# A change to a kernel

A Trainium2 kernel in Tile. Each change is traced through the code before it is run; then its result is given, and at the end why.

## The inputs

From the reference program:

~~~python
D_MODEL = 1024
BATCH = 1
SEQ = 1024
DEPTH = 1
GDN_HEADS = 4
GDN_HEAD_DIM = 128
GDN_WIDTH = GDN_HEADS * GDN_HEAD_DIM
CONV_WIDTH = 4
CHUNK = 64
SWA_HEADS = 8
SWA_HEAD_DIM = 64
SWA_WIDTH = SWA_HEADS * SWA_HEAD_DIM
DILATED_PATTERNS = ((128, 1), (512, 4), (2048, 16))
NUM_BUCKETS = 32
MAX_DISTANCE = 2048
MIX_WIDTH = GDN_WIDTH + SWA_WIDTH
IN_SIZES = (GDN_WIDTH, GDN_WIDTH, GDN_WIDTH, GDN_WIDTH, GDN_HEADS, GDN_HEADS,
            SWA_WIDTH, SWA_WIDTH, SWA_WIDTH)
IN_COLS = sum(IN_SIZES)
D_FF = ((-(-8 * D_MODEL // 3)) + 255) // 256 * 256
RMS_EPS = 1e-6
kernel_name = 'hybrid_gdn_dilated_swa_block'
_drawn_inputs = setup_inputs
def setup_inputs(seed: int = 0) -> dict:
    key = jax.random.key(seed)
    ks = jax.random.split(key, 16)
    f32 = jnp.float32
    nrm = lambda k_, shape, scale: jax.random.normal(k_, shape, f32) * scale
    dt = jnp.exp(jax.random.uniform(ks[4], (DEPTH, GDN_HEADS), f32, math.log(1e-3), math.log(1e-1)))
    return {
        'x': nrm(ks[0], (BATCH, SEQ, D_MODEL), 1.0),
        'w_in': nrm(ks[1], (DEPTH, D_MODEL, IN_COLS), D_MODEL ** -0.5),
        'conv_w': nrm(ks[2], (DEPTH, CONV_WIDTH, 3 * GDN_WIDTH), CONV_WIDTH ** -0.5),
        'a_log': jnp.log(jax.random.uniform(ks[3], (DEPTH, GDN_HEADS), f32, 1.0, 16.0)),
        'dt_bias': dt + jnp.log(-jnp.expm1(-dt)),
        'onorm_g': 1.0 + nrm(ks[5], (DEPTH, GDN_HEAD_DIM), 0.1),
        'rel_bias': nrm(ks[6], (NUM_BUCKETS, SWA_HEADS), 0.2),
        'w_out': nrm(ks[7], (DEPTH, MIX_WIDTH, D_MODEL), MIX_WIDTH ** -0.5),
        'g_mix_pre': 1.0 + nrm(ks[8], (DEPTH, D_MODEL), 0.1),
        'g_mix_post': 1.0 + nrm(ks[9], (DEPTH, D_MODEL), 0.1),
        'w_gate': nrm(ks[10], (DEPTH, D_MODEL, D_FF), D_MODEL ** -0.5),
        'w_up': nrm(ks[11], (DEPTH, D_MODEL, D_FF), D_MODEL ** -0.5),
        'w_down': nrm(ks[12], (DEPTH, D_FF, D_MODEL), D_FF ** -0.5),
        'g_ffn_pre': 1.0 + nrm(ks[13], (DEPTH, D_MODEL), 0.1),
        'g_ffn_post': 1.0 + nrm(ks[14], (DEPTH, D_MODEL), 0.1),
    }
def setup_inputs(seed=0):
    import zlib
    import numpy as np
    out = dict(_drawn_inputs(seed))
    spreads = {}
    factors = {}
    for name, (base, spread) in spreads.items():
        noise = np.random.default_rng([zlib.crc32(name.encode()), seed]).standard_normal(out[name].shape)
        drawn = base * np.exp(spread * noise) if base else spread * noise
        out[name] = __import__('jax').numpy.asarray(drawn.astype(out[name].dtype))
    for name, factor in factors.items():
        out[name] = (out[name] * factor).astype(out[name].dtype)
    return out
~~~

## The kernel

This version passes the check below. Parts that the changes do not touch are left out, as marked.

~~~python
import heapq
import math
from contextlib import ExitStack
import numpy as np
import concourse.bass as bass
import concourse.tile as tile
from concourse import mybir
from concourse._compat import with_exitstack
F32 = mybir.dt.float32
F32R = mybir.dt.float32r
BF16 = mybir.dt.bfloat16
AF = mybir.ActivationFunctionType
# ... lines 13 to 17 left out
P = 128
S = 1024
D = 1024
NT = S // P
KT = D // P
GH = 4
# ... lines 24 to 52 left out
ORDER = "k0,q0,bv0,k1,q1,k2,q2,k3,q3,bq0,bv1,bk0,v0,v1,v2,v3,bq1,bk1,bq2,bk2,bq3,bk3,gate0,gate1,gate2,gate3"
# ... lines 54 to 150 left out
class Event:
    def __init__(self):
        self.set = False
    def fire(self):
        self.set = True
# ... lines 156 to 160 left out
        self.ops = ops
# ... lines 162 to 169 left out
        self.alts, self.data = None, 0.0
# ... lines 171 to 177 left out
class Weaver:
# ... lines 179 to 181 left out
        self.wr, self.rd, self.ver, self.gone = {}, {}, {}, set()
# ... lines 183 to 196 left out
        ps, pn = dims[0]
# ... lines 198 to 220 left out
    def issue(self, op, start):
        op.fn(*op.args, **op.kw)
        if op.table not in (None, self.table):
            self.table, start = op.table, start + TABLE
        if op.port:
            start = max(start, self.port)
        end = start + op.cost
        if op.rows and op.rows != self.rows:
            self.rows, end = op.rows, end + SWITCH
        if op.port:
            self.port = end
        self.clock[op.eng] = end
        if op.dma:
            self.clock["D"] = max(self.clock["D"], end + 650.0) + op.move
            read, done, e = self.clock["D"] + 950.0, self.clock["D"] + 950.0, "D"
        else:
            read, done, e = end, end, op.eng
        for table, regs, t in ((self.rd, op.ins, read), (self.wr, op.outs, done)):
            for name, p, f in regs:
                assert name not in self.gone, name
                d = table.setdefault(name, {})
                o = d.get((p, f))
                d[p, f] = (t, e) if o is None or o[0] <= t else o
                self.ver[name] = self.ver.get(name, 0) + 1
    def spawn(self, gen, prio, slack=MARGIN, pace=0.0, eager=False):
        self.seq += 1
        s = Strand(gen, prio, self.seq, slack)
        s.pace, s.eager = pace, eager
        self.strands.append(s)
        self.fresh = True
        return s.done
# ... lines 252 to 289 left out
    def run(self, *until):
        while not all(e.set for e in until):
# ... lines 292 to 305 left out
            first = 1e30
            for s in live:
# ... lines 308 to 314 left out
                if v != s.ver:
                    s.ver = v
                    if isinstance(s.req, After):
                        own = [self.region(x) if s.req.part else (x.tensor.name, -1, -1) for x in s.req.aps]
                        s.data = max([t for n, q, f in own for (p, g), (t, _) in self.wr.get(n, {}).items() if p & q and f & g] + [0.0])
# ... lines 320 to 331 left out
                first = min(first, s.start)
            best = min((s for s in live if s.start == first), key=lambda s: s.prio)
# ... lines 334 to 338 left out
            best = min((s for s in same if s.start <= first), key=lambda s: (not s.safe, s.prio))
# ... lines 340 to 342 left out
            for op in best.req:
                start = max(start, self.clock[eng])
                self.issue(op, start)
# ... lines 346 to 348 left out
class Pool:
# ... lines 350 to 360 left out
    def closed(self):
        for n in self.names:
            for d in (self.w.rd, self.w.wr):
                self.w.edge[self.key] = max([self.w.edge.get(self.key, 0.0)] + [t for t, _ in d.pop(n, {}).values()])
    def ready(self, shape, dtype, name, tag=None, bufs=None):
# ... lines 366 to 368 left out
    def next_free(self, shape, dtype, name, tag=None, bufs=None):
# ... lines 370 to 373 left out
        return max([0.0] + [x for d in (self.w.rd, self.w.wr) for x, _ in d.get(h[-b], {}).values()])
# ... lines 375 to 378 left out
    def tile(self, shape, dtype, name, tag=None, bufs=None):
        kw = {"tag": tag or name}
        if bufs is not None:
            kw["bufs"] = bufs
        t = self.pool.tile(shape, dtype, name=name, **kw)
        b, h, w = bufs or self.bufs, self.tags.setdefault(tag or name, []), self.w
        base, n = self.base, t.tensor.name
        if len(h) >= b:
            o = h[-b]
            base = max([base] + [x for d in (w.rd, w.wr) for x, _ in d.get(o, {}).values()])
            w.gone.add(o)
        h.append(n)
        self.names.append(n)
        w.owner[n] = self
        w.rd[n] = {(-1, -1): (base, "")}
        return t
class Slots:
# ... lines 396 to 401 left out
    def ready(self, shape, dtype, name):
        return any(p.ready(shape, dtype, t, t, 1) for p, t in self.slots)
# ... lines 404 to 408 left out
    def tile(self, shape, dtype, name):
        p, t = min(((p, t) for p, t in self.slots if p.ready(shape, dtype, t, t, 1)),
                   key=lambda x: x[0].next_free(shape, dtype, x[1], x[1], 1))
        return p.tile(shape, dtype, name=name, tag=t, bufs=1)
# ... lines 413 to 423 left out
class Views:
    def __init__(self, w, tile):
        self.w = w
        self.views = [View(tile[:, i, :]) for i in range(tile.shape[1])]
    def slots(self):
        return [(self, i) for i in range(len(self.views))]
    def ready(self, shape, dtype, name, tag, bufs):
        return self.views[tag].free
    def next_free(self, shape, dtype, name, tag, bufs):
        n, _, f = self.w.region(self.views[tag].ap)
        return max(t for d in (self.w.rd, self.w.wr) for (_, g), (t, _) in d.get(n, {}).items() if f & g)
    def tile(self, shape, dtype, name, tag, bufs):
        self.views[tag].free = False
        return self.views[tag]
@with_exitstack
def block_kernel(ctx: ExitStack, tc: tile.TileContext, a, out):
    nc = tc.nc
    w = Weaver(nc)
    T, V, A, G, SY = (Engine(w, e, k) for e, k in (
        (nc.tensor, "PE"), (nc.vector, "V"), (nc.scalar, "A"), (nc.gpsimd, "G"), (nc.sync, "S")))
    ctx.enter_context(tc.manual_schedule(engines={ENG.PE, ENG.DVE, ENG.Activation, ENG.Pool, ENG.SP}))
    def mm(out, lhsT, rhs, start=True, stop=True):
        return T.matmul(out, lhsT, rhs, start=start, stop=stop)
    def tr(out, in_):
        return T.transpose(out, in_, ident[:])
    def mm3(ps, lh, ll, rh, rl, first, last):
        return [mm(ps, lh, rh, first, False), mm(ps, lh, rl, False, False), mm(ps, ll, rh, False, last)]
    def split(hi, lo, src, scale=None):
        if scale is None:
            yield Either(A.copy(hi, src), V.tensor_copy(hi, src), bias=BIAS)
            yield V.tensor_tensor(lo, src, hi.bitcast(F32), ALU.subtract)
        else:
            yield A.activation(hi, src, AF.Copy, scale=scale)
            yield V.scalar_tensor_tensor(lo, src, scale, hi.bitcast(F32), ALU.mult, ALU.subtract)
    def split_sb(hi, lo, src):
        yield Either(A.copy(hi, src), V.tensor_copy(hi, src), bias=BIAS)
        yield Either(*[e.tensor_tensor(lo, src, hi.bitcast(F32), ALU.subtract) for e in (V, G)])
    def pool(stack, name, bufs, space=None, side=None):
        return Pool(w, stack, tc, name, bufs, space, side)
    def issue(*ops):
        for op in ops:
            yield op
# ... lines 466 to 469 left out
    mhalf = pc.tile([P, 32], F32, name="mhalf")
    def rstd_from(pool, ss, scale, eps, tag, bufs=4, out=None):
        n = ss.shape[-1]
        m = pool.tile([P, n], F32, name=tag + "_m", bufs=bufs)
        yield V.tensor_scalar(m[:], ss, scale, eps, ALU.mult, ALU.add)
        r = pool.tile([P, n], F32, name=tag + "_r", bufs=bufs)[:] if out is None else out
        yield G.tensor_tensor(r, m[:], mhalf[:, :n], ALU.pow)
# ... lines 477 to 505 left out
    ev_r = [Event() for _ in range(NT)]
    ev_rb = [Event() for _ in range(2)]
    wp = pool(ctx, "wp", 1, side="right")
    rawS, wS, outS = Slots(wp, "wr", 4), Slots(wp, "w", 8), Slots(wp, "o", 4)
# ... lines 510 to 512 left out
    def h_of(k, t0, n):
        return (z[:, k % 4, t0 % 512:t0 % 512 + n] for z in hT[k // 4, t0 // 512])
    sh = ctx.enter_context(ExitStack())
    pj = pool(sh, "pj", 2, space=PSUM, side="right")
    order = [(x.rstrip("0123"), int(x[-1])) for x in ORDER.split(",")]
    base = {"q": 0, "k": 4, "v": 8, "gate": 12, "bq": 16, "bk": 20}
    def chunks(item):
        kind, i = item
        return [24 + 2 * i, 25 + 2 * i] if kind == "bv" else [base[kind] + i]
    loaded = {c: Event() for item in order for c in chunks(item)}
    wts = {}
    def load_w():
        yield SY.dma_start(gT[:], a["g_mix_pre_t"])
# ... lines 526 to 534 stand in the diff
                if not j:
                    wr = yield rawS.get([P, 4, P], F32, name="wr")
                    got[c].append(wr)
                yield SY.dma_start(got[c][i][:, j:j + 2, :], a["w_in"][c][:, k:k + 2, :])
# ... lines 539 to 554 stand in the diff
        for k in range(KT):
            yield from load_xt(k, 1)
        for t in range(4, NT):
            yield from load_x(t)
        ev_x.fire()
        for item in order[3:]:
            yield from load_item(item)
    def load_item(item):
        for c in chunks(item):
            z, evs = [], [[Event()] for _ in range(2)]
            for i in range(2):
                wr = yield rawS.get([P, 4, P], F32, name="wr")
                yield SY.dma_start(wr[:], a["w_in"][c][:, 4 * i:4 * i + 4, :])
                z.append(wr)
                evs[i][0].fire()
            w.spawn(prep_w(c, z, evs), 1)
    ev_x = Event()
    ev_wh = {(c, i): Event() for c in loaded for i in range(4)}
    def prep_w(c, raw, got):
        hi, lo = [], []
        for i in range(4):
            if c in (24, 25):
                z = yield wS.get([P, 2, WB], F32R, name="w")
            else:
                z = yield wS.get([P, 4, P], F32R, name="w")
            (lo if i % 2 else hi).append(z)
        wts[c] = hi, lo
        for i, (wh, wl) in enumerate(zip(hi, lo)):
            yield got[i][0]
            wr = raw[i]
            if c in (24, 25):
                k = 4 * (c - 24) + 2 * i
                yield After(wba[:])
                yield from split_sb(wh[:, :, 256:], wl[:, :, 256:], wba[:, k:k + 2, :])
                wh, wl, wx = wh[:, :, 0:256], wl[:, :, 0:256], wr[:].rearrange("p (k x) c -> p k (x c)", x=2)
            else:
# ... lines 591 to 599 stand in the diff
    def proj_first(hf, sinks):
        cs = chunks(order[0]) + chunks(order[1])
        ps = []
        for _ in cs:
            z = yield pj.get([P, 512], F32, name="pj")
            ps.append(z)
        vs = []
        if not hf:
            for t in range(4):
# ... lines 609 to 624 stand in the diff
                wS.put(*wts[c][0], *wts[c][1])
        evs = [w.spawn(sink(hf, z), 1) for sink, z in zip(sinks, ps)]
        for t, z in enumerate(vs):
            w.spawn(v_sink(0, t, v_rows(0, z), z), 1)
        return evs
    def proj_half(c, hf, sink):
        yield loaded[c]
        wh, wl = wts[c]
        ps = yield pj.get([P, 512], F32, name="pj")
        for k in range(KT):
            yield mm3(ps[:], wh[k // 4][:, k % 4, :], wl[k // 4][:, k % 4, :], *h_of(k, hf * 512, 512),
                      k == 0, k == KT - 1)
        if hf:
            wS.put(*wh, *wl)
        return w.spawn(sink(hf, ps), 1)
    def proj_qk(c0, m, ev):
        def sink(hf, ps):
            z = yield outS.get([P, 512], F32, name="bqk")
            f = rb[:, hf * 512:hf * 512 + 512]
            if c0 == 16:
                yield V.tensor_tensor(z[:].rearrange("p (i r j) -> p i r j", r=4, j=32), by_class(ps[:]), by_class(f), ALU.mult)
            else:
                yield V.tensor_tensor(z[:], ps[:], f, ALU.mult)
            pj.put(ps)
            c = (1 - hf if c0 == 16 else hf) * 512
            yield SY.dma_start((d_q if c0 == 16 else d_k)[m, :, c:c + 512], z[:])
            outS.put(z)
            ev[hf].fire()
        for hf in range(2):
# ... lines 654 to 664 stand in the diff
        return ops
    def v_sink(m, t, ps, bank):
        vs = yield outS.get([P, 4, 64], F32, name="vs")
        yield ev_r[t]
        r = rtok[:, t:t + 1]
        yield A.activation(vs[:], ps[:, 0:256].rearrange("p (h d) -> p h d", h=4), AF.Copy, scale=r)
        if not m:
            yield A.activation(bp[:, :, t], ps[:, 256:WB], AF.Copy, scale=r)
        (pj if m else pt).put(bank)
        yield SY.dma_start(d_v[t, :, 4 * m:4 * m + 4, :], vs[:])
        outS.put(vs)
        ev_v[m][t].fire()
    def proj_v(m, tiles=range(NT)):
        c0 = 24 + 2 * m
        yield loaded[c0]
        yield loaded[c0 + 1]
        for t in tiles:
            if m:
                bank = yield pj.get([P, 256], F32, name="pj")
            else:
# ... lines 685 to 691 stand in the diff
        if not m and tiles[-1] == NT - 1:
            w.spawn(beta_alpha(ev_v[0]), 2)
    def gate(*hs):
        def sink(h, hf, ps):
            z = yield gstS[h // 2, hf].get([P, 512], F32, name="gst")
            yield V.tensor_tensor(z[:], ps[:], rb[:, hf * 512:hf * 512 + 512], ALU.mult)
            pj.put(ps)
            gates.append((z, d_gt[h, :, hf * 512:hf * 512 + 512]))
            if not hf:
                first[h] = z
# ... lines 702 to 706 left out
        for hf in range(2):
# ... lines 708 to 712 left out
    gates, silued, silu, first = [], [], set(), {}
    ev_silu = Event()
    gstS = {}
    for i, x in enumerate((outS, rawS)):
        for hf in range(2):
# ... lines 718 to 720 left out
    def gate_silu(part):
        yield [A.activation(z[:], z[:], AF.Silu) for z, _ in part]
        for z, dst in part:
            silu.add(z.tensor.name)
        if len(first) == GH and all(z.tensor.name in silu for z in first.values()):
            ev_silu.fire()
        for z, dst in part:
            yield SY.dma_start(dst, z[:])
            if z not in first.values():
# ... lines 730 to 732 left out
    ev_q2, ev_k2 = ([[Event() for _ in range(2)] for _ in range(4)] for _ in range(2))
    ev_v = [[Event() for _ in range(NT)] for _ in range(2)]
    ev_xt = {(k, hf): Event() for k in range(KT) for hf in range(2)}
# ... lines 736 to 741 left out
    def const(name, shape, src):
        t = pl.tile(shape, F32, name=name)
# ... lines 744 to 772 left out
    def beta_alpha(evs):
        for e in evs:
            yield e
        eb = pl.tile([P, GH, NT], F32, name="eb")
        yield A.activation(eb[:], bp[:, 0:4, :], AF.Exp, scale=-1.0)
# ... lines 778 to 807 left out
        yield [mm(gp[:, 32 * i:32 * i + 32], m, gf)
               for i, m in enumerate((tri[:], trisw[:], tgt[:], halves[:, 0, :], halves[:, 1, :]))]
# ... lines 810 to 817 left out
    def bias_rev():
# ... lines 819 to 826 left out
        sls, pss = [slice(j * 384, (j + 1) * 384) for j in range(2)], []
# ... lines 828 to 830 left out
        yield [mm(ps[0:AH, 0:384], rb[:], oh[:, sl]) for ps, sl in zip(pss, sls)]
        for ps, sl in zip(pss, sls):
# ... lines 833 to 852 left out
    def tok_major(src, b, after):
        yield After(after)
        tp = yield pt.get([P, 4, P], F32, name="tp")
        yield [tr(tp[:, k, :], src(4 * b + k)) for k in range(4)]
        return tp
    def sumsq(tp, ss):
        sq = yield pk.get([P, 4, P], F32, name="sq4", bufs=1)
        yield A.activation(sq[:], tp[:], AF.Square)
# ... lines 861 to 863 left out
    ev_k, ev_q, ev_kq = ([Event() for _ in range(GH)] for _ in range(3))
    def post_k(h, raw, evs):
        for e in evs:
# ... lines 867 to 876 left out
        for b in range(2):
            sl = slice(4 * b, 4 * b + 4)
            tp = yield from tok_major(lambda k: ys[:, k * P:(k + 1) * P], b, ys[:])
            ss = pk.tile([P, 4], F32, name="ssk")
            yield from sumsq(tp, ss[:])
# ... lines 882 to 885 left out
            yield V.tensor_tensor(kn[:, sl, :], tp[:], f[:].unsqueeze(2).broadcast_to([P, 4, P]), ALU.mult)
            pt.put(tp)
# ... lines 888 to 893 left out
    def post_q(h, raw, evs):
        for e in evs:
# ... lines 896 to 904 left out
        for b in range(2):
            tp = yield from tok_major(lambda k: kq[:, k, 1:3, :], b, kq[:])
            yield from sumsq(tp, ssq[:, 4 * b:4 * b + 4])
            pt.put(tp)
# ... lines 909 to 914 left out
    ev_kk, ev_odd, kk_ops = [Event() for _ in range(GH)], [Event() for _ in range(GH)], []
    def intra(h):
# ... lines 917 to 940 left out
        for z, f in zip(dT, (nbeta, rk)):
# ... lines 942 to 949 left out
        kks, ops = [], []
        own, name = (pt, "tp") if h % 2 else (pm, "pm")
        for b in range(2):
            kk = yield own.get([P, 4, 2, 64], F32, name=name)
            kks.append(kk)
            for k in range(4):
                t = 4 * b + k
                ops += [mm(kk[0:64, k, :, :], kq[:, t, 0, :], kq[:, t, 0:2, :]),
                        mm(kk[64:128, k, :, :], kq[:, t, 3, :], turned(kq[:, t, 2:4, :]))]
        if h % 2:
            while not kk_ops:
                yield ev_kk[h - 1]
            yield kk_ops.pop() + ops
            ev_kk[h].fire()
        else:
            kk_ops.append(ops)
            ev_kk[h].fire()
            yield ev_kk[h + 1]
        for b, kk in enumerate(kks):
            sl = slice(4 * b, 4 * b + 4)
# ... lines 970 to 976 left out
    def post_v(h, raw, evs):
        for e in evs:
# ... lines 979 to 985 left out
        for b in range(2):
            tp = yield from tok_major(lambda k: ys[:, k * P:(k + 1) * P], b, ys[:])
            yield V.tensor_tensor(kn[:, 4 * b:4 * b + 4, :], tp[:],
                                  beta[:, h, 4 * b:4 * b + 4].unsqueeze(2).broadcast_to([P, 4, P]), ALU.mult)
            pt.put(tp)
# ... lines 991 to 993 left out
    def inverse(evs):
        for e in evs:
# ... lines 996 to 1007 left out
        yield mm(rp[:, 0:32], perm[:], rq[:].rearrange("p h t -> p (h t)"))
# ... lines 1009 to 1025 left out
        a21 = pv.tile([P, 32, 32], F32, name="a21", tag="tmp0")
        yield SY.dma_start(a21[:], d_a[:, :, 0:32])
# ... lines 1028 to 1034 left out
        gs = [pv.tile([P, 2, 4, P], F32, name="gs%d" % e, tag=tag) for e, tag in enumerate(("X", "tmp1"))]
        w.spawn(solve(a21, uz, B, gs), 3, MARGIN, PACE)
    ev_g_out = [Event() for _ in range(GH)]
    ev_gs = {(q, b): Event() for q in range(GH) for b in range(2)}
    def solve(a21, uz, B, gs):
        yield After(a21[:], uz[:], B[:])
        zps, ops = [], []
        for z in range(2):
            zp = yield pm.get([P, 16, 32], F32, name="pm")
            zps.append(zp)
            ops += [mm(zp[o:o + 32, u, :], a21[o + 32:o + 64, 16 * z + u, :], uz[o + 32:o + 64, 16 * z + u, :])
                    for u in range(16) for o in (0, 64)]
        yield ops
        zz = pv.tile([P, 32, 32], F32, name="zz", bufs=1)
        for z, zp in enumerate(zps):
# ... lines 1050 to 1054 left out
        t2s, ops = [], []
        for z in range(2):
            t2 = yield pm.get([P, 16, 32], F32, name="pm")
            t2s.append(t2)
            ops += [mm(t2[o + 32:o + 64, u, :], zz[o:o + 32, 16 * z + u, :], B[o:o + 32, 16 * z + u, 0:32])
                    for u in range(16) for o in (0, 64)]
        yield ops
        for z, t2 in enumerate(t2s):
# ... lines 1063 to 1066 left out
        for q0 in range(0, GH, 2):
            ggs, ops = [], []
            for q in (q0, q0 + 1):
                for b in range(2):
                    gg = yield (pt if q > q0 else pm).get([P, 4, 2, 64], F32, name="tp" if q > q0 else "pm")
                    ggs.append((q, b, gg))
                    for k in range(4):
                        u = q * 8 + b * 4 + k
                        for c in range(2):
                            o = c * 64
                            r = attnT[o:o + 64, u, :, :]
                            ops.append(mm(gg[o:o + 64, k, :, :], B[o:o + 64, u, :], turned(r) if c else r))
            yield ops
# ... lines 1080 to 1106 left out
    raw2 = [pk.tile([P, 3 + S], F32, name="raw") for _ in range(2)]
# ... lines 1108 to 1110 left out
    for z in raw2:
        w.spawn(issue(V.memset(z[:, 0:3], 0.0)), 0)
# ... lines 1113 to 1117 left out
    def main():
        fin = []
        pair = []
        for _ in range(2):
            raw = yield from new_raw()
            pair.append((raw, []))
        for hf in range(2):
            evs = yield from proj_first(hf, [raw_sink(raw, True) for raw, _ in pair])
            for (_, ev), e in zip(pair, evs):
# ... lines 1127 to 1129 left out
        for n, (kind, i) in enumerate(order):
# ... lines 1131 to 1153 left out
                if i < 2:
                    yield from gate(i)
                elif i == 2:
                    yield from gate(2, 3)
            else:
                yield from proj_qk(base[kind], i, (ev_q2 if kind == "bq" else ev_k2)[i])
    with ExitStack() as s0:
        px = pool(s0, "px", 1)
# ... lines 1162 to 1170 stand in the diff
            if hf and k > 1:
                yield ev_first
# ... lines 1173 to 1185 stand in the diff
            yield SY.dma_start(x[:], a["x"][t * P:(t + 1) * P, :])
            done_in.append(w.spawn(norm_in(t, x), 1, SPREAD))
        def norm_in(t, x):
            ss = px.tile([P, 1], F32, name="ss%d" % t)
            yield After(x[:])
            if t > 3:
                yield ev_v[0][3]
            yield A.activation(junk[:], x[:], AF.Square, accum_out=ss[:])
            px.put(x)
            m = px.tile([P, 1], F32, name="n0_m", bufs=4)
            yield V.tensor_scalar(m[:], ss[:], 1.0 / D, EPS, ALU.mult, ALU.add)
            yield G.tensor_tensor(rtok[:, t:t + 1], m[:], mhalf[:, 0:1], ALU.pow)
            ev_r[t].fire()
            if t % 4 == 3:
                for i in range(t - 3, t):
                    yield ev_r[i]
                yield After(rtok[:, t - 3:t + 1], ident[:])
                tp = yield pt.get([P, 4, P], F32, name="tp")
                yield [tr(tp[:, i, :], rtok[:, t - 3 + i:t - 2 + i].broadcast_to([P, P])) for i in range(4)]
                yield A.copy(rb[:, (t - 3) * P:(t + 1) * P], tp[:].rearrange("p k j -> p (k j)"))
# ... lines 1206 to 1212 stand in the diff
        ev_main = w.spawn(main(), 9)
        w.run(ev_x)
        w.run(*done_in, ev_v0)
    pv = pool(s1, "pv", 1)
    ev_pv.fire()
    w.spawn(bias_rev(), 4)
    w.run(ev_main_v, ev_bias, *ev_g_out)
    w.run(*ev_post)
# ... lines 1221 to 1229 left out
    ev_o = [Event() for _ in range(NT)]
    c_in = {}
    ev_c = [Event() for _ in range(NT)]
# ... lines 1233 to 1248 left out
    def chain():
        for t in range(NT):
# ... lines 1251 to 1254 left out
            for c in range(2):
                nat = slice(c * 64, c * 64 + 64)
                sw = slice(64 - c * 64, 128 - c * 64)
# ... lines 1258 to 1261 left out
                else:
                    p1 = yield cp.get([P, GH, P], F32, name="p1")
                    yield [mm(p1[:, h, :], kq[:, h, 2 * c:2 * c + 2, :], st[:, h, :]) for h in range(GH)]
# ... lines 1265 to 1270 left out
                yield [mm(p2[:, h, :], gg[:, h, :], R[:, h, :]) for h in range(GH)]
                if not end:
                    yield A.copy(vn[nat, :, :], p2[nat, :, :])
                    p3 = yield cp.get([P, GH, P], F32, name="p3", tag="p1")
                    yield [mm(p3[:, h, :], kd[:, h, :], vn[:, h, :]) for h in range(GH)]
# ... lines 1276 to 1287 left out
    def chain_o1(o, p1, sw, us):
        for h in range(GH):
            yield A.activation(o[sw, h, :], p1[sw, h, :], AF.Copy, scale=egsw[sw, us[h]:us[h] + 1])
        cp.put(p1)
    def chain_out(o, t):
# ... lines 1293 to 1302 left out
        tp = yield banks.get([P, GH, 2, 64], F32, name="otp")
        yield [tr(tp[:, h, :, :], o[:, h, :]) for h in range(GH)]
        ch.put(o)
        ot = yield ch.get([P, GH, 2, 64], F32, name="ot", bufs=1)
        for c in range(2):
            yield A.activation(ot[:, :, c, :], tp[:, :, 1 - c, :], AF.Copy, scale=onorm[:])
        banks.put(tp)
# ... lines 1310 to 1317 left out
    ev_att = [[Event() for _ in range(4)] for _ in range(PAIRS)]
    a_order = [(0, 0), (1, 0), (0, 1), (1, 1), (0, 2), (0, 3), (1, 2), (1, 3)]
    def pair_loads():
        kept = {}
        for z, m in a_order:
            c0 = (1 - z) * 512
            yield ev_q2[m][z]
            qs = yield at.get([P, 512], F32, name="qs")
            yield SY.dma_start(qs[:], d_q[m, :, c0:c0 + 512])
            yield ev_k2[m][z]
            if m not in kept:
                ks = yield at.get([P, S], F32, name="ks")
                kf = yield at.get([P, 768], F32, name="kf")
                yield SY.dma_start(ks[:, 0:512], d_k[m, :, 0:512])
                strip = yield at.get([P, 2, SW], F32, name="strip")
                yield SY.dma_start(strip[:], d_bias[2 * m:2 * m + 2].rearrange("h p s -> p h s"))
                kept[m] = ks, kf, strip
            else:
                ks, kf, strip = kept[m]
                yield SY.dma_start(ks[:, 512:], d_k[m, :, 512:])
            w.spawn(pair_prep(z, m, qs, ks, kf, strip, c0), 3)
    def pair_prep(z, m, qs, ks, kf, strip, c0):
        n, y = 512 - 256 * z, 256 - 256 * z
        x = ks[:, 512 * z:512 * z + n]
        yield After(x, late=LATE)
        yield A.copy(kf[:, y:y + n].rearrange("p (r x) -> p r x", r=4), x.rearrange("p (x r) -> p r x", r=4))
        yield After(qs[:], ks[:, 512 * z:512 * z + 512], strip[:], late=LATE)
        cur[z, m] = qs, ks, kf, strip, c0
# ... lines 1346 to 1366 left out
    def scores(z, m, I0, group, before, got):
        yield ev_ld[z, m]
        yield before
        qs, ks, kf, strip, c0 = cur[z, m]
# ... lines 1371 to 1376 left out
        ps = {}
        for I, e, wn, wf, _ in todo:
# ... lines 1379 to 1385 left out
        got.fire()
        ops = []
        rows = [slice(0, 64), slice(64, P)]
        for I in (I0, I0 + 1):
            q0 = (7 - I) * P - c0
            wn, wf = 2 * P if I else P, 0 if I < 2 else P if I < 6 else 2 * P
            step = 32 if wf else P
            for r in range(0, P, step):
                for e in range(2):
                    x, y = ps[I, e]
                    ops.append(mm(x[r:r + step, y:y + wn], qs[rows[e], q0 + r:q0 + r + step], ks[rows[e], (I + 1) * P - wn:(I + 1) * P]))
            if wf:
                for r in range(4):
                    c = 3 - r
                    own, other = (c * 64 if z else 256 + c * P) - c % 2 * 64, 256 + c * P
                    for e in range(2):
# ... lines 1402 to 1404 left out
                        ops.append(mm(ps[I, e][0][32 * r:32 * r + 32, wn:wn + wf], qs[rows[e], q0 + 32 * r:q0 + 32 * r + 32], x))
        yield ops
# ... lines 1407 to 1414 left out
    def soft(z, m, e, I, group, Sr, place, used, strip, wn, wf):
        bank, y0 = place
        ps = bank[:, y0:y0 + wn + wf]
# ... lines 1418 to 1426 left out
        for b, (x, y, bias) in enumerate(parts):
            o, p = (z_[:, x:y] if len(bias.ap) == 2 else z_[:, x:y].rearrange("p (b y) -> p b y", b=2) for z_ in (Sr, ps))
            yield V.tensor_tensor_reduce(out=o, in0=p, in1=bias, scale=-0.125, scalar=mx[:, 0:1] if b else 3.0e38,
# ... lines 1430 to 1446 left out
        tp = yield banks.get([P, 4, P], F32, name="tp")
# ... lines 1448 to 1458 left out
    def values(z, m, Xs):
# ... lines 1460 to 1478 left out
        tt = sub(tmp[:], [list(tmp[:].ap[0]), [P, 4], [-1, 4], [-4, 32]], 127)
# ... lines 1480 to 1488 left out
    def attention():
        turn, before = Event(), Event()
        turn.fire()
        before.fire()
        for z, m in a_order:
            group = {"n": 0, "turn": turn, ("ev", 0): Event(), ("ev", 1): Event()}
            turn = group["ev", 1]
            for i in (0, 2):
                got = Event()
# ... lines 1498 to 1522 left out
    def load_first(first):
        for k in range(4):
            wr = yield pr.get([P, 512], F32, name="wor", bufs=4)
# ... lines 1526 to 1528 left out
    def load_wo():
        raw = []
        for k in range(4):
            wr = yield pr.get([P, D], F32, **(dict(name="y3") if k < 2 else dict(name=("gpost", "gpre")[k - 2], bufs=1)))
# ... lines 1533 to 1535 left out
        first = []
# ... lines 1537 to 1543 left out
        for b in range(2):
            yield from wo_block(1, b)
            for k in range(4):
                if b:
                    wr = yield woS.get([P, 512], F32, name="wor")
                    yield SY.dma_start(wr[:], a["w_out"][4 + k][:, 512 * b:512 * b + 512])
                else:
                    wr = first[k]
# ... lines 1552 to 1573 left out
    def mix_load(t, part):
# ... lines 1575 to 1596 left out
        else:
            yield ev_silu
            yield After(x[:])
            for h in range(GH):
                yield Either(*[e.tensor_tensor(x[:, h, :], x[:, h, :], first[h][:, tl], ALU.mult) for e in (V, G)])
# ... lines 1602 to 1610 left out
        yield from split_sb(hi[:], lo[:], x[:])
# ... lines 1612 to 1614 left out
    def first_done():
        yield ev_gt
        outS.put(*first.values())
# ... lines 1618 to 1624 left out
    ev_tr = [Event() for _ in range(NT)]
# ... lines 1626 to 1628 left out
    def out_proj():
        for t in range(NT):
            evs, ys, ps = [], {1: Event()}, []
            parts = [(0, 0), (1, 0), (0, 1), (1, 1)] if t else [(0, 0), (0, 1), (1, 0), (1, 1)]
            for part, b in parts:
# ... lines 1634 to 1638 left out
                for k in range(4):
                    yield ev_wo[4 * part + k][b]
                    yield mm3(ps[b][:], mh[:, k, :], ml[:, k, :], *(z[:, k, :] for z in wo[part, b]),
# ... lines 1642 to 1646 left out
                if part:
                    evs.append(w.spawn(evacuate(ys, b, ps[b]), 0))
# ... lines 1649 to 1651 left out
            w.spawn(residual(t, ys, evs), 0 if t == NT - 1 else 2)
# ... lines 1653 to 1660 left out
    def residual(t, ys, evs):
        tl = slice(t * P, (t + 1) * P)
# ... lines 1663 to 1668 left out
        for e in evs:
# ... lines 1670 to 1677 left out
        for b in range(2):
            sl = slice(512 * b, 512 * b + 512)
# ... lines 1680 to 1685 left out
        for b in range(2):
            sl = slice(512 * b, 512 * b + 512)
# ... lines 1688 to 1690 left out
        for b in range(2):
# ... lines 1692 to 1694 left out
            tp = yield banks.get([P, 4, P], F32, name="tp3")
            yield [tr(tp[:, k, :], yt[:, (4 * b + k) * P:(4 * b + k + 1) * P]) for k in range(4)]
            if t < 4:
                x = yield h2S.get([P, 4, P], F32, name="h2s")
                yield A.copy(x[:], tp[:])
                yield SY.dma_start(d_h2[t, :, 4 * b:4 * b + 4, :], x[:])
                h2S.put(x)
            else:
                yield ev_h2
                x = yield h2["raw"].get([P, 4, P], F32, name="h2r")
                yield A.copy(x[:], tp[:])
                raw.append(x)
                if b:
                    hi, lo = (z[:, :, (t - 4) * P:(t - 3) * P] for z in h2["B22"])
                    yield from split(hi, lo, tp[:])
            banks.put(tp)
# ... lines 1711 to 1734 left out
    ev_low = [Event() for _ in range(4)]
    ev_T = Event()
    ev_rl, ev_comb = ([Event() for _ in range(4)] for _ in range(2))
# ... lines 1738 to 1745 left out
    def low(t):
        yield ev_tr[t]
        R = yield from reload(t)
        for x, nm in zip(R, ("B11", "B21")):
            hi, lo = (z[:, :, t * P:(t + 1) * P] for z in h2[nm])
            yield from split_sb(hi, lo, x[:])
# ... lines 1752 to 1763 left out
    def combine(t):
# ... lines 1765 to 1768 left out
        for dst, x, y in ((b11, b12, b11), (b12, b22, b12), (b22, b22, b11), (b21, b21, b22)):
            yield Either(*[e.tensor_tensor(dst[:], x[:], y[:], ALU.subtract) for e in (V, G)])
        for nm, x in (("T2", b22), ("T1", b11), ("T3", b12), ("T4", b21)):
            hi, lo = (z[:, :, t * P:(t + 1) * P] for z in h2[nm])
            yield from split_sb(hi, lo, x[:])
# ... lines 1774 to 1782 left out
    ev_blk = {(p, nm, x): Event() for p in range(NP) for nm in NM for x, _ in STEPS}
# ... lines 1784 to 1802 left out
    def grant_blocks():
        for p, (x, _) in work:
# ... lines 1805 to 1809 left out
    def prep_block(p, nm, key, x):
# ... lines 1811 to 1813 left out
        yield from split_sb(hi[:], lo[:], x[:])
        wblk[p, nm, key] = hi, lo
        ev_blk[p, nm, key].fire()
    def prep_pair(p, nm):
        def tt(out, x, y, op):
            return Either(*[e.tensor_tensor(out[:], x[:], y[:], op) for e in (V, G)])
        for i in range(2):
            for j in range(2):
                yield ev_raw[p, nm, i, j, "late"]
                if p >= NE and i == 0:
                    yield from prep_block(p, nm, ("A11", "A12")[j], wraw[p, nm, 0, j, "late"])
        a11, a12, a21, a22 = [wraw.pop((p, nm, i, j, "late")) for i in range(2) for j in range(2)]
# ... lines 1826 to 1834 stand in the diff
        sums.put(s1)
        for key, x in (("S3", a21), ("S4", a12), ("A22", a22)):
            yield from prep_block(p, nm, key, x)
            raws.put(x)
    def prep_early(nm):
        for p in range(NE):
            for j in range(2):
                yield ev_raw[p, nm, 0, j, "early"]
                x = wraw.pop((p, nm, 0, j, "early"))
# ... lines 1844 to 1854 left out
    def gate_up():
        zs, ev = {}, {}
        for n, (p, (x, y)) in enumerate(work):
            if n == 3:
                ev_pass[7].fire()
            if x == "A11":
                zs[p] = {nm: {} for nm in NM}
                ev[p] = {nm: {x: Event() for x in [x for x, _ in STEPS] + ["C11", "C12", "C21", "C22"]} for nm in NM}
# ... lines 1863 to 1867 left out
            for nm in NM:
# ... lines 1869 to 1873 left out
                wh, wl = wblk.pop((p, nm, x))
                bh, bl = h2[y]
                for k in range(4):
                    kk = slice(k * P, k * P + P)
                    yield mm3(ps[:], wh[:, kk], wl[:, kk], bh[:, k, :], bl[:, k, :], k == 0, k == 3)
                blks.put(wh, wl)
# ... lines 1880 to 1927 left out
    def hidden_sums(p, hs, done):
# ... lines 1929 to 1935 left out
        def tt(out, x, y, op):
            return Either(*[e.tensor_tensor(out[:], x[:], y[:], op) for e in (V, G)])
# ... lines 1938 to 1941 left out
        a11, a12, a21, a22 = (hs[key] for key in ("C11", "C21", "C12", "C22"))
# ... lines 1943 to 1946 left out
        yield tt(s1, a21, a22, ALU.add)
        yield from put("S1", s1, False)
        yield from put("A22", a22)
        yield tt(a21, a11, a21, ALU.subtract)
        yield from put("S3", a21)
        yield tt(a11, s1, a11, ALU.subtract)
        temps.put(s1)
        yield from put("S2", a11, False)
        yield tt(a12, a12, a11, ALU.subtract)
        temps.put(a11)
# ... lines 1957 to 1984 left out
    DSTEPS = (("A11", "B11", 1), ("S1", "T1", 5), ("S2", "T2", 6), ("S3", "T3", 7), ("A12", "B21", 2),
# ... lines 1986 to 1988 left out
    ev_db = {(j, x): Event() for j in range(NP) for x, _, _ in DSTEPS}
    ev_pd = Event()
    ev_acc = {(m, t): Event() for m in range(1, 8) for t in range(4)}
    ev_c = {(t, i): [Event() for _ in range(2)] for t in range(NT) for i in range(2)}
    ev_end = [Event(), Event()]
    ev_gl, ev_sums = Event(), Event()
    def load_down():
        for n, (x, y, _) in enumerate(DSTEPS):
# ... lines 1997 to 2010 left out
    def prep_a(ax, ap, key):
        ev_half[key] = Event()
        yield After(ax[:])
        yield from split_sb(ap[0][:], ap[1][:], ax[:])
        draw_a.put(ax)
        ev_half[key].fire()
    def prep_b(j, n, ap):
        x, y, _ = DSTEPS[n]
# ... lines 2019 to 2023 left out
        if y in sums:
            z, p, q = (r[k] for k in sums[y])
            yield After(p[:], q[:])
            yield Either(*[e.tensor_tensor(z[:], p[:], q[:], ALU.subtract) for e in (V, G)])
# ... lines 2028 to 2030 left out
        yield from split_sb(ap[2][:], ap[3][:], z[:])
# ... lines 2032 to 2037 left out
    def down():
        for x, y, m in DSTEPS:
            def part(j, t, i):
                ah, al, bh, bl = dw[j, x]
                c = slice(t * P, t * P + P)
                a, b = cols(m, t)[i]
                return mm3(ps[t, i][:, 0:b - a], ah[:, c], al[:, c], bh[:, a:b], bl[:, a:b], j == 0, j == NP - 1)
# ... lines 2045 to 2222 left out
~~~

## The check

Each version is built for the chip and then run in the instruction-level simulator with its race detector on. The run must end, and the outputs must be finite and agree with the reference within bounds. A version can fail by a data race, a semaphore race, a deadlock, NaN or inf, wrong values, a read of memory that it has not written, or a refusal by the build. The simulator fills memory that was never written with NaN and refuses most reads of bytes that still belong to an earlier tile. Tile gives a tile its slot at its first write; tiles of one tag take their slots in the order in which the code first writes them, while other ready work may be reordered; a deadlock over slots is found when the kernel is built.

## Change 1, to the kernel above

~~~diff
--- before.py
+++ after.py
@@ -526,9 +526,7 @@
         first = chunks(order[0]) + chunks(order[1])
         vs = chunks(order[2])
         got = {c: [] for c in first + vs}
-        evs = {c: [[Event() for _ in range(2)] for _ in range(2)] for c in first}
-        for c in vs:
-            evs[c] = [[Event()] for _ in range(2)]
+        evs = {c: [[Event() for _ in range(2)] for _ in range(2)] for c in first + vs}
         for k in range(0, KT, 2):
             i, j = k // 4, k % 4
             for n, c in enumerate(first):
@@ -539,16 +537,20 @@
                 evs[c][i][j // 2].fire()
                 if not k:
                     w.spawn(prep_w(c, got[c], evs[c]), 1)
-                yield from load_xt(k + n, 0)
+                if k and not n:
+                    yield from load_xt(k, 0)
             if not k:
                 yield SY.dma_start(wba[:], a["w_ba"])
             c = vs[i]
             wr = yield rawS.get([P, 4, P], F32, name="wr")
             got[c].append(wr)
-            yield SY.dma_start(wr[:], a["w_in"][c][:, 2 * j:2 * j + 4, :])
-            evs[c][j // 2][0].fire()
-            if not j:
-                w.spawn(prep_w(c, got[c], evs[c]), 1)
+            for n in range(2):
+                if n:
+                    yield from load_xt(k + 1, 0)
+                yield SY.dma_start(wr[:, 2 * n:2 * n + 2, :], a["w_in"][c][:, 2 * (j + n):2 * (j + n) + 2, :])
+                evs[c][j // 2][n].fire()
+                if not j and not n:
+                    w.spawn(prep_w(c, got[c], evs[c]), 1)
         yield SY.dma_start(ident[:], a["c_ident"])
         for t in range(4):
             yield from load_x(t)
@@ -591,9 +593,14 @@
                 wh, wl, wx = wh[:], wl[:], wr[:]
             for j, ev in enumerate(got[i]):
                 yield ev
-                x = (slice(None), slice(2 * j, 2 * j + 2) if len(got[i]) > 1 else slice(None))
+                n = wx.shape[1] // len(got[i])
+                x = (slice(None), slice(n * j, n * j + n))
                 yield After(wx[x], part=len(got[i]) > 1)
-                yield from split_sb(wh[x], wl[x], wx[x])
+                if c == chunks(order[0])[0] and not i and not j:
+                    yield V.tensor_copy(wh[x], wx[x])
+                    yield V.tensor_tensor(wl[x], wx[x], wh[x].bitcast(F32), ALU.subtract)
+                else:
+                    yield from split_sb(wh[x], wl[x], wx[x])
                 ev_wh[c, 2 * i + j].fire()
             rawS.put(wr)
         loaded[c].fire()
@@ -609,16 +616,27 @@
                 z = yield pt.get([P, 4, P], F32, name="tp")
                 vs.append(z)
         for k in range(KT):
-            for c, z in zip(cs, ps):
+            if vs and k < 2:
+                for c in cs:
+                    yield ev_wh[c, k // 2]
+                yield ev_xt[k, hf]
+                o0, o1 = (mm3(z[:], wh[0][:, k, :], wl[0][:, k, :], *h_of(k, 0, 512), k == 0, False)
+                          for z, (wh, wl) in zip(ps, (wts[c] for c in cs)))
+                yield [o0[0], o0[2], o1[0], o0[1], o1[1], o1[2]]
+            for c, z in zip(cs, ps) if not vs or k > 1 else ():
                 yield ev_wh[c, k // 2]
                 yield ev_xt[k, hf]
                 wh, wl = wts[c]
                 yield mm3(z[:], wh[k // 4][:, k % 4, :], wl[k // 4][:, k % 4, :], *h_of(k, hf * 512, 512),
                           k == 0, k == KT - 1)
-            if vs and k % 2:
-                yield ev_wh[24 + k // 4, k % 4 - 1]
-                for t, z in enumerate(vs):
-                    yield v_ops(0, t, v_rows(0, z), k - 1)
+            if vs:
+                yield ev_wh[24 + k // 4, k % 4]
+                ops = [v_ops(0, t, v_rows(0, z), [k]) for t, z in enumerate(vs)]
+                if k < 2:
+                    yield [op for o in ops for op in (o[0], o[2])] + [o[1] for o in ops]
+                else:
+                    for o in ops:
+                        yield o
         if hf:
             wS.slots = wS.slots[:8]
             for c in cs:
@@ -654,11 +672,11 @@
             yield from proj_half(c0 + m, hf, sink)
     def v_rows(m, bank):
         return bank if m else bank[:].rearrange("p k j -> p (k j)")[:, 0:WB]
-    def v_ops(m, t, ps, k0):
+    def v_ops(m, t, ps, ks):
         c0 = 24 + 2 * m
         ops = []
-        wh, wl = (z[k0 % 4 // 2] for z in wts[c0 + k0 // 4])
-        for k in (k0, k0 + 1):
+        for k in ks:
+            wh, wl = (z[k % 4 // 2] for z in wts[c0 + k // 4])
             h, l = (z[:, k % 2, :] if not m else z[:].rearrange("p (k x) c -> p k (x c)", x=2)[:, k % 2, :]
                     for z in (wh, wl))
             ops += mm3(ps[:], *h_of(k, t * P, P), h, l, k == 0, k == KT - 1)
@@ -685,7 +703,7 @@
                 bank = yield pt.get([P, 4, P], F32, name="tp")
             ps = v_rows(m, bank)
             for k0 in range(0, KT, 2):
-                yield v_ops(m, t, ps, k0)
+                yield v_ops(m, t, ps, (k0, k0 + 1))
                 if t == NT - 1:
                     wS.put(*(z[k0 % 4 // 2] for z in wts[c0 + k0 // 4]))
             w.spawn(v_sink(m, t, ps, bank), 1)
@@ -1162,9 +1180,9 @@
         gT = px.tile([P, KT], F32, name="gT")
         junk = px.tile([P, D], BF16, name="junk")
         done_in = []
-        def load_xt(k, hf):
+        def load_xt(k, hf, queue=SY):
             x = yield px.get([P, 512], F32, name="xT", bufs=6)
-            yield SY.dma_start(x[:], a["x_t"][k, :, hf * 512:hf * 512 + 512])
+            yield queue.dma_start(x[:], a["x_t"][k, :, hf * 512:hf * 512 + 512])
             done_in.append(w.spawn(prep_xt(k, hf, x), 1))
         def prep_xt(k, hf, x):
             yield After(x[:], gT[:])
@@ -1173,13 +1191,15 @@
             hi, lo = (z[:, k % 4, :] for z in hT[k // 4, hf])
             f = gT[:, k:k + 1]
             yield A.activation(hi, x[:], AF.Copy, scale=f)
+            if not k and not hf:
+                yield ev_wh[chunks(order[0])[0], 0]
             yield V.scalar_tensor_tensor(lo, x[:], f, hi.bitcast(F32), ALU.mult, ALU.subtract)
             px.put(x)
             ev_xt[k, hf].fire()
         def warm():
             tp = yield pt.get([P, 4, P], F32, name="tp")
             yield V.memset(junk[:, 0:512], 0.0)
-            yield [mm(tp[:].rearrange("p k j -> p (k j)"), junk[:, 0:P], junk[:, 0:512]) for _ in range(10)]
+            yield [mm(tp[:].rearrange("p k j -> p (k j)"), junk[:, 0:P], junk[:, 0:512]) for _ in range(7)]
             pt.put(tp)
         def load_x(t):
             x = yield px.get([P, D], F32, name="xn", bufs=3)
@@ -1206,7 +1226,10 @@
                 pt.put(tp)
                 ev_rb[t // 4].fire()
         w.spawn(issue(V.memset(mhalf[:], -0.5)), 0)
+        first_act = px.tile([P, 1], F32, name="first_act")
+        w.spawn(issue(A.activation(first_act[:], mhalf[:, 0:1], AF.Copy, scale=mhalf[:, 0:1])), 0)
         wS.more(px, "pw", 8)
+        w.spawn(load_xt(0, 0, A), 1)
         w.spawn(load_w(), 2)
         w.spawn(warm(), 0)
         w.spawn(load_consts(), 3)
@@ -1826,9 +1849,9 @@
         s1 = yield sums.get([P, 512], F32, name="s1")
         yield After(a21[:], a22[:])
         yield tt(s1, a21, a22, ALU.add)
-        yield tt(a21, a11, a21, ALU.subtract)
         yield tt(a11, s1, a11, ALU.subtract)
         yield from prep_block(p, nm, "S2", a11)
+        yield tt(a21, a22, a11, ALU.subtract)
         yield tt(a12, a12, a11, ALU.subtract)
         raws.put(a11)
         yield from prep_block(p, nm, "S1", s1)
~~~

### Trace

1. The hunks in order.
 - `load_w`: the value chunks 24 and 25 get two events per half. `load_xt(0, 0)` leaves the loop, and the value DMA is split in two (tag `wr`).
 - `prep_w`: the slice width becomes `wx.shape[1] // len(got[i])`. The first piece of chunk 4 goes to VectorE only.
 - `proj_first`: matmuls for k < 2 are reordered (two `pj` banks, four `tp` banks).
 - `v_ops` and `proj_v`: a list of k replaces `k0`.
 - `load_xt`: a queue argument. `prep_xt(0, 0)` waits on `ev_wh[4, 0]`. `warm`: 7 matmuls instead of 10.
 - Spawns: a new tile `first_act`, and `load_xt(0, 0, A)`.
 - `prep_pair`: S3 is computed as `a22 - a11`, after S2.

2. Coverage of the x loads. The old loop loaded k+n for k = 0, 2, 4, 6 and n = 0, 1. The new one loads k = 2, 4, 6 under `if k and not n`, k+1 = 1, 3, 5, 7 in the value loop, and 0 through the spawn. All eight `ev_xt[k, 0]` are fired, each once.

3. Value DMA indices. For j = 0 the source rows are 0:2 and 2:4; for j = 2 they are 4:6 and 6:8. The destination is `wr[:, 0:2]`, then `wr[:, 2:4]`. These are the bytes that `2 * j:2 * j + 4` carried. `evs[c][j // 2][n]` covers (0,0), (0,1), (1,0), (1,1). Can `raw[i]` be read too early? `prep_w` is spawned at j = 0 with one element in the list, but `yield got[i][0]` precedes `wr = raw[i]`, and the second append precedes the firing of `evs[c][1][0]`.

4. Widths in `prep_w`. For chunks 4 and 0, `wx` is [P, 4, P] with two events, so n = 2: slices 0:2 and 2:4. For 24 and 25, `wx` is [P, 2, 256], so n = 1: rows 0 and 1, which match the halves `wr[:, 0:2]` and `wr[:, 2:4]`. For `load_item`, one event gives n = 4, the full slice. `ev_wh[c, 2 * i + j]` is now fired for 0..3 on chunks 24 and 25. The beta/alpha columns 256: are split before the j loop, so event (24, 0) also covers them; `wba` is loaded before that `prep_w` is spawned.

5. Slots. `wr` has four: chunk 4, chunk 0 and chunk 24's first at k = 0, and chunk 24's second at k = 2. At k = 4 a fifth is needed. It can come from `rawS.put(wr)` of chunk 4 at i = 0, whose two events fired at k = 0 and k = 2, and `prep_w` waits on no matmul. The `w` tags: 8 + 8 = 16 against 4 chunks times 4 tiles. No cycle.

6. Does the new wait in `prep_xt(0, 0)` close a loop? It holds one of six `xT` slots until `ev_wh[4, 0]`. That event needs only chunk 4's first DMA, issued in `load_w` before any `load_xt` that could run out of slots, and two VectorE ops in `prep_w`. `prep_w` never waits on `ev_xt`. Closed.

7. `proj_first` at k = 0. `o0` and `o1` are triples of (hi·hi, hi·lo, lo·hi). The issued list holds all six, with `o0[0]` and `o1[0]` the first in their banks, carrying `k == 0`. The Trainium skill's PSUM page says a `first_mm` write clears the whole bank's bits and later writes add where the bit is set; each group has its own bank and its start comes first. At k = 1 nothing starts. From k = 2 the old loop runs, with the stop at 7. Both `ev_wh[c, 0]` and `ev_xt[k, 0]` are waited on before the operands are taken.

8. The value matmuls: `v_ops(0, t, ..., [k])` gives three ops. The list issues o[0], o[2] for each t, then every o[1]; four `tp` tiles are four banks, and o[0] starts each. The wait is `ev_wh[24 + k // 4, k % 4]`: k = 0 gives (24, 0), k = 3 gives (24, 3), k = 7 gives (25, 3). The tile `z[k % 4 // 2]` with row `k % 2` is piece 2i + j of step 4. `proj_v` passes `(k0, k0 + 1)`, both in one tile, so its puts stay right.

9. Who writes gT before `prep_xt(0, 0)` reads it? The load of x row 0 no longer follows the gT DMA in one strand. `After(x[:], gT[:])` counts an unwritten tile as 0.0. But x's recorded arrival is at least 650 + 950 past issue, while `load_w`'s first request is the gT DMA on an idle SY queue. `run` takes `first = min` of starts, so gT is issued well before the activation. Closed by that selection rule, given the printed lines.

10. The ScalarE DMA: the DMA page says copies issued from ACT are HWDGE, as from SP, so a plain copy there is legal. Tile tracks its completion.

11. `first_act` reads `mhalf` as input and as a scale. Who writes it? The memset is spawned two lines earlier at the same priority 0, in another strand, with no event between. Could ScalarE's op be issued first, since VectorE also has the `raw2` memsets queued? How an operation's start is computed when its input has no recorded write stands in left-out lines. With equal starts, `min` takes the earlier strand, the memset. No printed line shows the inversion, so this stays the riskiest point, not a finding. The output `first_act` is read by nobody; [P, 1] F32 with a pointer scale is legal, and the space growth is small.

12. `warm` writes fewer matmuls to a bank that nobody reads. Harmless.

13. `prep_pair`: old S3 = a11 − a21. New: a11 becomes S2 = a21 + a22 − a11, then a21 = a22 − S2 = a11 − a21. It is the same value up to fp32 rounding. Does anything overwrite an operand early? `prep_block("S2", a11)` only reads a11; `raws.put(a11)` comes after both uses; a22 is unmodified until its own block; s1 has already read the old a21. S4 = a12 − S2 is unchanged.

14. Weighing. Indices, bank starts, events and algebra all close. The riskiest new accesses are `mhalf` in `first_act`, ordered by spawn order in the printed selection, and gT in `prep_xt(0, 0)`, closed by the minimum-start rule. If the first inverted, the failure would be a read of unwritten memory. The forecast is that the version passes.

Verdict before the run: it passes the check (chance of passing: 76 in 100).

### Result

The version read memory that it had not written, or went out of bounds.

~~~text
RuntimeError: Attempt to read data for sbuf tensor mhalf_67 (id: 7) accessed memory that's uninitialized
~~~

## Trying a fix

The message says that `mhalf_67` was read before anything wrote it. Step 11 names the two lines but lets spawn order settle them. The memset and `A.activation(first_act[:], ...)` stand in separate strands with no event between. The memsets of `raw2` are spawned earlier, also at priority 0, and share VectorE's clock: once one is issued, `self.clock[op.eng] = end` moves that clock on, while ScalarE's is likely still at zero. `run` takes the smallest start, so the activation is likely emitted before the memset; the left-out lines hold the rest. The added spawn of `first_act` set it off. The repair has to fix the emission order. `After` would not do, since it counts an unwritten tile as 0.0; one strand yields the memset, then the activation.

~~~diff
--- before.py
+++ after.py
@@ -1226,7 +1226,7 @@
                 pt.put(tp)
                 ev_rb[t // 4].fire()
-        w.spawn(issue(V.memset(mhalf[:], -0.5)), 0)
         first_act = px.tile([P, 1], F32, name="first_act")
-        w.spawn(issue(A.activation(first_act[:], mhalf[:, 0:1], AF.Copy, scale=mhalf[:, 0:1])), 0)
+        w.spawn(issue(V.memset(mhalf[:], -0.5),
+                      A.activation(first_act[:], mhalf[:, 0:1], AF.Copy, scale=mhalf[:, 0:1])), 0)
         wS.more(px, "pw", 8)
         w.spawn(load_xt(0, 0, A), 1)
~~~

A strand hands over its next request only after the previous one is issued, so the memset precedes the activation and Tile sees an ordinary write-then-read. No tile or slot is added. The order of ScalarE's first operations may shift. A hidden second fault could sit in the read of `gT` by `prep_xt(0, 0)`, but its DMA can start at once while x's recorded arrival is later. A pass is likely. Chance of passing: 87 in 100.

The patched version passed the check.

The run confirms that one strand, memset first, removes the unwritten read and that the check meets no second fault behind it; the patched version was not run on a chip. The patch cures the order. It gives up the freedom of ScalarE's first activation to start before VectorE's memset. Why the activation came first, VectorE's moved clock, rests partly on left-out lines, as the try says, and the run does not test it. That a strand hands over its next request only after the previous one is issued rests on left-out lines too; the pass agrees with it.

## Why change 1 failed

The rule that decides the case: dependencies follow the order of emission, so a read gets no edge from a write emitted after it. That an `After` on a tile not yet written adds no wait for the write comes from the printed `+ [0.0]` in `run`.

Before the change nothing read `mhalf` so early. Its printed readers are the `pow` operations, and the one in `norm_in` follows `After(x[:])`, hence a DMA's arrival.

On a chip the early activation would put garbage into `first_act`, which no printed line reads. The memset still fills `mhalf` for its real readers, so no output is harmed: only the checker objects.

The trace in hindsight. Step 11 went wrong. It asked the right question, named the `raw2` memsets, then closed with "With equal starts, `min` takes the earlier strand, the memset". Equal starts were assumed, though the memsets it had just named share the writer's engine. By the step's own rule, even among equal starts and priorities the `raw2` memsets, spawned earlier, come before the `mhalf` one. Spawn order is therefore no order between engines, and neither strand has an `Event` or `After`.

Step 14 repeated the error: "ordered by spawn order in the printed selection".

Step 9's suspicion about `gT` was not the fault: the patched version still loads x row 0 in a strand apart from `load_w`, and it passed.

To carry over. When a change spawns a bare op in its own strand that reads a tile another strand initialises, find what makes the write be emitted first, such as an event or one shared strand; equal priority and earlier spawning do not, since the two engines' clocks may differ.
